# A change to a kernel

A Trainium2 kernel in raw Bass. Each change is traced through the code before it is run; then its result is given, and at the end why.

## The inputs

From the reference program:

~~~python
D_MODEL = 1024
BATCH = 1
SEQ = 512
DEPTH = 2
HEAD_DIM = 64
N_HEADS = 16
D_MIX = N_HEADS * HEAD_DIM
N_HEADS_A = 8
N_KV_A = 2
WINDOW = 128
N_HEADS_B = 4
MOBA_BLOCK = 256
MOBA_TOPK = 3
N_HEADS_C = 4
C_KV_LATENT = 128
N_IDX_HEADS = 4
IDX_DIM = 64
DSA_TOPK = 256
D_FF = 2816
N_BUCKETS = 32
MAX_DISTANCE = 128
RMS_EPS = 1e-6
Q_BLOCK = 128
A_Q = N_HEADS_A * HEAD_DIM
A_KV = N_KV_A * HEAD_DIM
B_QKV = N_HEADS_B * HEAD_DIM
C_Q = N_HEADS_C * HEAD_DIM
C_QIDX = N_IDX_HEADS * IDX_DIM
COL_SIZES = (A_Q, A_KV, A_KV, B_QKV, B_QKV, B_QKV, C_Q, C_KV_LATENT, C_QIDX, IDX_DIM, N_IDX_HEADS)
D_IN = A_Q + 2 * A_KV + 3 * B_QKV + C_Q + C_KV_LATENT + C_QIDX + IDX_DIM + N_IDX_HEADS
N_A_LAYERS = DEPTH // 2
N_B_LAYERS = DEPTH - N_A_LAYERS
A_HEADS = 8
A_HEAD_DIM = D_MODEL // A_HEADS // 2
B_HEADS = 16
B_HEAD_DIM = D_MODEL // B_HEADS
CONV_WIDTH = 3
SUBLN_EPS = 1e-5
NEG_INF = -1e30
_drawn_inputs = setup_inputs
def setup_inputs(seed=0):
    out = dict(first_inputs(seed))
    for name, value in second_inputs(seed + 1).items():
        if name != "x":
            out[name + "_2"] = value
    return out
def setup_inputs(seed=0):
    import zlib
    import numpy as np
    out = dict(_drawn_inputs(seed))
    spreads = {}
    factors = {'a_lam_q1_2': 3.794, 'a_lam_k1_2': 3.22, 'b_f_2': 25.896, 'b_norm_pre_2': 6.304}
    for name, (base, spread) in spreads.items():
        noise = np.random.default_rng([zlib.crc32(name.encode()), seed]).standard_normal(out[name].shape)
        drawn = base * np.exp(spread * noise) if base else spread * noise
        out[name] = __import__('jax').numpy.asarray(drawn.astype(out[name].dtype))
    for name, factor in factors.items():
        out[name] = (out[name] * factor).astype(out[name].dtype)
    return out
~~~

## The kernel

This version passes the check below. Parts that the changes do not touch are left out, as marked.

~~~python
import math
from contextlib import ExitStack
import numpy as np
import concourse.bass as bass
from concourse import mybir
T, D, F, P = 512, 1024, 2816, 128
DEPTH, HD = 2, 64
KT, NT = D // P, T // P
FB = F // P
HALVES = 2
FH = FB // HALVES
BUCKETS, MAX_DIST, WINDOW = 32, 128, 128
# ... lines 13 to 15 left out
SCALE = HD ** -0.5
RMS_EPS, SUBLN_EPS = 1e-6, 1e-5
MASKED = -1e30
# ... lines 19 to 22 left out
PACK = P * NT * (NT + 1) // 2
LAMBDA_INIT = 0.8 - 0.6 * math.exp(0.0)
QP, KA, KB, CKV, QI, KI, VA, VB = 0, 8, 9, 11, 12, 14, 15, 16
W_IN_COLS = {KA: 4, KB: 8, KB + 1: 9, CKV: 14, QI: 15, QI + 1: 16, KI: 17, VA: 5, VB: 10, VB + 1: 11} | {
    QP + p: b for p, b in enumerate((0, 1, 2, 3, 6, 7, 12, 13))}
W_IN_ORDER = [KI, QI, QI + 1, CKV, KA, VA, VB, VB + 1, KB, KB + 1] + [QP + p for p in range(8)]
MIX_Q = 10
KI_COLS = D_IN - W_IN_COLS[KI] * P
FG_ROW, FG_COLS = 96, 112
# ... lines 32 to 37 left out
def off(i):
    return P * i * (i + 1) // 2
WIDE = dict(phases=[[(3, 0)], [(2, 0), (0, 3 * P)], [(1, 0)]], tiles=[slice(3, 4), slice(0, 3, 2), slice(1, 2)],
            groups=[(0,), (1, 3), (2,)], turn_at={0: 0, 1: 0, 3: T - P, 2: 0},
            slot_at={0: 0, 1: T, 3: 2 * T - P, 2: 2 * T}, spans=[(0, T), (T, T), (2 * T, 2 * P)],
            parts=[[0, 1], [2, 3], [4, 5]])
NARROW = dict(phases=[[(3, 0), (2, NEAR)], [(1, 0), (0, NEAR)], []], tiles=[slice(2, 4), slice(0, 2), None],
              groups=[(0, 2), (1, 3)], turn_at={0: 0, 2: NEAR, 1: 0, 3: NEAR},
# ... lines 46 to 51 stand in the diff
    plan = dict(NARROW if narrow else WIDE, narrow=narrow, sparse=stage.startswith("mix") and not early)
    plan["act_groups"] = range(len(plan["groups"])) if early else (0, 2)
    plan["pool_tiles"] = range(NT) if early else (0, 1)
    pieces = [[(x, i, at) for x in range(2) for i, at in part] for part in plan["phases"]]
    plan["pieces"] = pieces
    plan["before"] = [sum(len(q) for q in pieces[:ph]) for ph in range(len(pieces) + 1)]
# ... lines 58 to 60 left out
        plan[key] = [ph for ph in plan["used"]
                     if any((i in plan["pool_tiles"]) == pool for i, _ in plan["phases"][ph])]
# ... lines 63 to 76 left out
def program(nc, A, out, stages):
# ... lines 78 to 80 left out
    UNIT, BASE = [], {}
# ... lines 82 to 90 left out
        BASE[name] = len(UNIT)
        UNIT.extend(UNITS[kind(name)])
    MIX = {n: i for i, n in enumerate(n for n in stages if n[:3] == "mix")}
# ... lines 94 to 136 left out
    JOB, HEAD, OUTB, VT_FIRST = {}, {}, {}, {}
# ... lines 138 to 142 left out
    PLAN = {(n, p): pair_plan(n, p) for n in stages if n[:3] in ("mix", "fox") for p in range(NP)}
# ... lines 144 to 166 left out
    with ctx:
# ... lines 168 to 173 left out
        def put(name, shape, at=None, dt=f32):
# ... lines 175 to 193 left out
        proj = put("proj", [P, 24, T], big_at)
# ... lines 195 to 200 left out
        k_sp = put("k_sp", [P, T], val_at + 4 * 7 * T)
# ... lines 202 to 213 left out
        score = put("score", [P, PACK], score_at)
# ... lines 215 to 243 left out
        v_sp_t = put("v_sp_t", [P, T], big_at + 4 * 23 * T)
# ... lines 245 to 273 left out
        bank = [ctx.enter_context(nc.psum_tensor(f"bank{i}", [P, T], f32)) for i in range(8)]
# ... lines 275 to 278 left out
        STATB, OUT = bank[2], bank[7]
# ... lines 280 to 285 left out
        Q_RING = 3
# ... lines 287 to 301 left out
        t_ready, hhi_ready, h_ready = sem("t_ready"), sem("hhi_ready"), sem("h_ready")
# ... lines 303 to 310 left out
        idxw_turned, dots_ready, rel_ready, score_ready = (sem("idxw_turned"), sem("dots_ready"), sem("rel_ready"),
                                                           sem("score_ready"))
        score_masked, pen_ready = sem("score_masked"), sem("pen_ready")
        ckvn_ready, kvup_done, kv_ready = sem("ckvn_ready"), sem("kvup_done"), sem("kv_ready")
        vt_turned, vt_ready = sem("vt_turned"), sem("vt_ready")
        s_ready, s_biased, p_ready, sink_ready = sem("s_ready"), sem("s_biased"), sem("p_ready"), sem("sink_ready")
# ... lines 317 to 331 left out
        def softmax_job(stage, n):
            if stage.startswith("mix"):
                lo = HD * (n % 2)
# ... lines 335 to 342 left out
            if stage == "diff":
                h, lo = n // 2, HD * (n % 2)
                return dict(q=proj[lo:lo + HD, h, :], k=proj[lo:lo + HD, KT + h, :], window=False,
                            bias=lambda i, h=h: bias_diff[:, h, T - P * (i + 1):T])
            lo = HD * (n % 2)
            return dict(q=proj[lo:lo + HD, 2 * KT + n // 2 % Q_RING, :], k=proj[lo:lo + HD, n // 2, :], window=False, decay=n,
                        bias=lambda i: causal[:, T - P * (i + 1):T])
        def keys(job, i):
            first = P * max(0, i - 1) if job["window"] else 0
# ... lines 352 to 367 left out
        gain_at, at = {}, 0
# ... lines 369 to 384 left out
        BEFORE = {b: a for a, b in NEXT.items()} | {stages[0]: None}
# ... lines 386 to 389 left out
        def wait_x(eng, stage, k):
            if stage is None:
                eng.wait_ge(bank_free[k % 2], k // 2 + 1)
            elif stage in X_FIRST:
                eng.wait_ge(x_done, X_FIRST[stage] + k + 1)
            else:
# ... lines 396 to 404 stand in the diff
            def load(c, src, j=None):
                nk, cols = UNIT[c]
                if c >= 2:
                    sp.wait_ge(lo_ready, c - 1 if j is None else c - 1 + 2 * j)
# ... lines 409 to 413 left out
            def ff(name, up_a, up_b, down):
                for hf in range(HALVES):
                    c = BASE[name] + 30 * hf
                    first = hf * FH * P
# ... lines 418 to 456 left out
            for name in stages:
# ... lines 458 to 462 left out
                elif kind(name) == "mix":
                    w = kview(A["w_in"], l)
                    for i, b in enumerate(W_IN_ORDER):
                        cb = W_IN_COLS[b]
# ... lines 467 to 485 left out
        def _(pool):
# ... lines 487 to 492 left out
            chain(nc.gpsimd.affine_select(out=ident[:, :], in_=ident[:, :], compare_op=ALU.not_equal, fill=1.0,
                                          base=0, pattern=[[-1, P]], channel_multiplier=1))
# ... lines 495 to 549 left out
            def low(c):
                pool.wait_ge(lo_ready, c)
                pool.wait_ge(hi_ready, c + 1)
                nc.gpsimd.tensor_tensor(w_lo[c % 2][:, 0:KT, :], raw[c % 2][:, 0:KT, :],
                                        w_hi[c % 2][:, 0:KT, :].bitcast(f32), ALU.subtract).then_inc(lo_ready, 1)
            store_bias_rows()
            before = None
            for name in stages:
                if name in POOL_SUM:
                    sum_squares(lambda k: wait_x(pool, before, k), xres)
                if name in MIX:
                    if MIX[name] == 0:
# ... lines 562 to 578 stand in the diff
                    if MIX:
                        pool.wait_ge(s_biased, NT * JOB[name])
                    spread_bias(bias_diff[:, :, :], 2, T)
                    for v in range(KT):
                        normalise(name, v)
                if name == "fox":
                    pool.wait_ge(o_ready, OUTB["fox"])
                    chain(nc.gpsimd.memset(causal[:, :], 0.0))
                    chain(nc.gpsimd.affine_select(out=causal[:, :], in_=causal[:, :], compare_op=ALU.is_ge,
                                                  fill=MASKED / SCALE, base=T - P, pattern=[[-1, T]],
                                                  channel_multiplier=1))
# ... lines 590 to 592 left out
                    for h in range(16):
                        row, col = 32 * (h % 4), h // 4
                        for n, part in enumerate(fparts):
                            to, r = (decay_q, row + n) if n < 2 else (decay_k, row + n)
                            pool.dma_start(to[r:r + 1, col, :],
                                           part[FG_ROW + h:FG_ROW + h + 1, :]).then_inc(decay_in, 16)
# ... lines 599 to 610 left out
                before = name
        @block.scalar
        def _(act):
            def hi(c, j=0, also=None):
                if c >= len(UNIT):
                    return
                nk, cols = UNIT[c]
                if also is not None:
                    act.wait_ge(*also)
                if c >= 2:
                    act.wait_ge(mm_done, c - 1 + 2 * j)
                act.wait_ge(raw_full[c % 2], 16 * (c // 2 + 1) + 16 * j)
                nc.scalar.activation(w_hi[c % 2][:, 0:nk, 0:cols], raw[c % 2][:, 0:nk, 0:cols],
                                     ACT.Copy).then_inc(hi_ready, 1)
# ... lines 625 to 631 left out
            def h_high(name, k):
# ... lines 633 to 640 left out
                nc.scalar.activation(h_hi[:, k, :], xres[:, k, :], ACT.Copy, scale=gain(g, l, k)).then_inc(hhi_ready, 1)
# ... lines 642 to 731 left out
            def conv_ff(name):
# ... lines 733 to 736 left out
                for hf in range(HALVES):
                    c = BASE[name] + 30 * hf
                    cv = CV[name] + FH * hf
                    lead = 2 if hf == 0 else 1
# ... lines 741 to 773 left out
            def turn_value(stage, g, dst):
                act.wait_ge(vt_turned, VT_FIRST[stage] + g + 1)
                w = dst.shape[2]
                nc.scalar.activation(dst, TURN[g % 2][:, 0:NT * w].rearrange("p (b w) -> p b w", w=w),
                                     ACT.Copy).then_inc(vt_ready, 1)
            def exps(stage, n):
# ... lines 780 to 783 left out
                for i in range(NT):
                    act.wait_ge(s_biased, NT * g + i + 1)
# ... lines 786 to 788 left out
            def probs_out(stage, v):
                g = HEAD[stage] + v
                for n, (b, *_) in enumerate(TURN_GROUPS):
# ... lines 792 to 795 left out
                    nc.scalar.activation(probs_t[:, SLOT_AT[b]:SLOT_AT[b] + w], TURN[n][:, 0:w],
                                         ACT.Copy).then_inc(pt_odd if n == 1 else pt_even, 1)
            def head_out(stage, v):
                act.wait_ge(pv_done, HEAD[stage] + v + 1)
                nc.scalar.activation(proj[:, v, :], OUT[:, :], ACT.Copy)
                nc.scalar.activation(proj[:, KT + v, :], OUT[:, :], ACT.Square).then_inc(o_sq, 1)
            def pair_exps(stage, p, ph):
                plan = PLAN[stage, p]
                first = NT * (JOB[stage] + 2 * p) + plan["before"][ph]
                for j, (x, i, _) in enumerate(plan["pieces"][ph]):
                    n = 2 * p + x
                    g, w = JOB[stage] + n, keys(softmax_job(stage, n), i)[1]
                    if p >= 2:
                        act.wait_ge(pt_turned, TURNED[stage, p - 2] + len(PLAN[stage, p - 2]["groups"]) * (x + 1))
                    act.wait_ge(s_biased, first + j + 1)
# ... lines 811 to 814 left out
                if plan["narrow"] and ph in plan["used"]:
                    act.wait_ge(sinkin_ready, HA * MIX[stage] + 2 * p + ph + 1)
                    both = sink_e[:, pair_rows(stage, p), plan["tiles"][ph]]
                    nc.scalar.activation(both, both, ACT.Exp).then_inc(sink_ready, 1)
            def pair_turned(stage, p, part):
                plan = PLAN[stage, p]
                for s in plan["parts"][part]:
# ... lines 822 to 827 left out
                    nc.scalar.activation(PROBS_T2[kind(stage)][x][:, at:at + w], TURN[s % 2][:, 0:w],
                                         ACT.Copy).then_inc(pt_even, 1)
            def pair_out(stage, p):
                act.wait_ge(pv_done, HEAD[stage] + 2 * p + 2)
                nc.scalar.activation(O_HI[kind(stage)][p], OUT[:, :], ACT.Copy).then_inc(ohi_ready, 1)
            def pair_slots(stage, q0):
                for p in range(-1, NP):
                    nxt = p + 1 < NP
                    if p >= 1:
                        pair_out(stage, p - 1)
                    for part in range(3):
                        if p >= 0:
# ... lines 840 to 847 stand in the diff
                nc.scalar.activation(proj[:, KT + v, :], OUT[:, :], ACT.Identity, bias=sub_eps[:, 0:1],
                                     scale=1.0).then_inc(sub_out, 1)
            def sub_sqrt(v):
                act.wait_ge(sub_inv, v + 1)
                nc.scalar.activation(proj[:, KT + v, :], proj[:, KT + v, :], ACT.Sqrt).then_inc(sub_root, 1)
            def sub_high(v):
                act.wait_ge(sub_norm, v + 1)
                nc.scalar.activation(h_hi[:, v, :], proj[:, 2 * KT + v, :], ACT.Copy).then_inc(ohi_ready, 1)
# ... lines 856 to 876 left out
            for k in range(0, KT, 2):
                act.wait_ge(x_turned, k + 1)
                nc.scalar.activation(xres[:, k, :], bank[0][:, :], ACT.Copy).then_inc(bank_free[0], 1)
# ... lines 880 to 882 left out
            nc.scalar.activation(gains[:, :], bank[5][:, 0:P], ACT.Copy).then_inc(rows_out, 1)
# ... lines 884 to 896 left out
            def token_spread():
                act.wait_ge(sum_ready, 1)
                nc.scalar.activation(rstd[:, :], STATB[:, :], ACT.Copy).then_inc(rstd_ready, 1)
            def channel_rows():
                act.wait_ge(rows_turned, 1 + 2 * DEPTH)
                nc.scalar.activation(g_few[:, :], bank[7][:, FEW_AT:FEW_AT + DEPTH + 1], ACT.Copy).then_inc(rows_out, 1)
                for i in range(2 * DEPTH):
                    nc.scalar.activation(conv[:, i // 2, 2 * (i % 2):2 * (i % 2) + 2, :],
                                         bank[7][:, 4 * FB * i:4 * FB * (i + 1)].rearrange("p (c j) -> p c j", c=2),
                                         ACT.Copy).then_inc(rows_out, 1)
                for r, (_, _, heads) in enumerate(TABLES):
                    for a, w in ((0, T), (1, P)):
                        act.wait_ge(tab_mm, 2 * len(TABLES))
                        nc.scalar.activation(brow[r][0:heads, T * a:T * a + w], TABLE_OUT[r][a][0:heads, :],
                                             ACT.Copy).then_inc(tab_row, 1)
                act.wait_ge(lam_ready, 1)
                nc.scalar.activation(lam_e[:, :], lam_e[:, :], ACT.Exp).then_inc(lam_ready, 1)
            for name in stages:
# ... lines 915 to 931 left out
                if name not in SQUARED:
                    hi(c + 3)
                if kind(name) == "ffn":
                    gated_ff(name)
# ... lines 936 to 942 stand in the diff
                            wait_evacuated(act, c + i)
                            if cb == KA:
                                nc.scalar.activation(k_swap[0:HD, :], proj[HD:P, KA, :], ACT.Copy)
                            nc.scalar.activation((k_idx if cb == KI else k_swap)[HD:P, :], proj[0:HD, cb, :],
                                                 ACT.Copy).then_inc(shifted, 1)
                        if cb == CKV:
# ... lines 949 to 971 stand in the diff
                elif kind(name) == "diff":
                    for i in range(2, 3 * KT):
                        hi(c + i + 2)
                    for g in range(KT):
                        turn_value(name, g, v_all[:, :, P * g:P * (g + 1)])
# ... lines 977 to 1007 left out
            for t in range(NT):
                for a in range(2):
                    act.wait_ge(y_turned, 2 * t + a + 1)
                    nc.scalar.activation(ytok[:, t, T * a:T * (a + 1)], bank[3 + 2 * (t % 2) + a][:, :],
                                         ACT.Copy).then_inc(y_out, 1)
        @block.vector
        def _(dve):
# ... lines 1015 to 1021 left out
            def lo(c, j=0):
                if c >= len(UNIT):
                    return
                nk, cols = UNIT[c]
                dve.wait_ge(hi_ready, c + 1 + 2 * j)
                nc.vector.tensor_tensor(w_lo[c % 2][:, 0:nk, 0:cols], raw[c % 2][:, 0:nk, 0:cols],
                                        w_hi[c % 2][:, 0:nk, 0:cols].bitcast(f32), ALU.subtract).then_inc(lo_ready, 1)
# ... lines 1029 to 1033 left out
            def h_low(name, k):
                g, l = PRE_GAIN[name]
                dve.wait_ge(hhi_ready, KT * PRE[name] + k + 1)
                nc.vector.scalar_tensor_tensor(h_lo[:, k, :], xres[:, k, :], gain(g, l, k), h_hi[:, k, :].bitcast(f32),
                                               ALU.mult, ALU.subtract).then_inc(h_ready, 1)
            def half_low(name, k, half):
# ... lines 1040 to 1045 left out
                nc.vector.scalar_tensor_tensor(h_lo[:, k, tok], xres[:, k, tok], gain(g, l, k), h_hi[:, k, tok].bitcast(f32),
                                               ALU.mult, ALU.subtract).then_inc(h_ready if half else h_first, 1)
# ... lines 1048 to 1098 left out
            def divided(c, dst, j=0, rows=slice(0, P)):
                dve.wait_ge(mm_done, c + 1 + 2 * j)
                nc.vector.tensor_tensor(dst, result(c)[rows, :], rstd[rows, :], ALU.mult).then_inc(bank_free[c % 2], 1)
# ... lines 1102 to 1162 left out
            def conv_ff(name):
                l = int(name[-1])
                for hf in range(HALVES):
                    c = BASE[name] + 30 * hf
                    a0, cv = FF[name] + FH * hf, CV[name] + FH * hf
                    def taps(dst, src, ch, count):
                        dve.wait_ge(tap_ready, count)
                        nc.vector.scalar_tensor_tensor(dst[:, 1:T], src[:, 0:T - 1], conv[:, l, 1, DS(ch, 1)],
                                                       dst[:, 1:T], ALU.mult, ALU.add).then_inc(conv_step, 1)
                        dve.wait_ge(conv_step, count)
                        nc.vector.scalar_tensor_tensor(dst[:, 2:T], src[:, 0:T - 2], conv[:, l, 0, DS(ch, 1)],
                                                       dst[:, 2:T], ALU.mult, ALU.add).then_inc(conv_done, 1)
                    lead = 2 if hf == 0 else 1
# ... lines 1176 to 1199 left out
                    for j in range(lead):
                        pair(j, first=(j == 0))
                    with dve.Fori(lead, FH - 1) as j:
                        pair(j)
# ... lines 1204 to 1213 stand in the diff
                    if h < HI - 1:
                        chain(ins)
                ins.then_inc(score_ready, 1)
# ... lines 1217 to 1226 stand in the diff
                        nc.vector.tensor_scalar(pen[:, off(t):off(t + 1)], tile, TAKEN / 2, LEFT_OUT, ALU.is_gt,
                                                ALU.mult).then_inc(pen_ready, 1)
            def bias_max(stage, n):
                job, g = softmax_job(stage, n), JOB[stage] + n
                if n == 0:
                    dve.wait_ge(tab_back, 16 * (3 if MIX else 1))
                for i in range(NT):
# ... lines 1234 to 1237 left out
                    nc.vector.tensor_tensor_reduce(biased[:, off(i):off(i) + w], SCORES[i][:, 0:w], job["bias"](i), -SCALE,
                                                   -TAKEN, ALU.add, ALU.min, nmax[:, g % 4, i:i + 1]).then_inc(s_biased, 1)
            def invert_sums(stage, v):
                dve.wait_ge(p_ready, NT * (JOB[stage] + 2 * v + 1))
# ... lines 1242 to 1247 left out
            def difference(v):
                m = 2 * (v % 2)
                a, b = PROBS["diff"][m:m + 2]
                dve.wait_ge(p_ready, NT * (JOB["diff"] + 2 * v + 2))
# ... lines 1252 to 1259 left out
            def pair_max(stage, p, ph):
                plan = PLAN[stage, p]
                first = NT * (JOB[stage] + 2 * p) + plan["before"][ph]
                if p == 0 and ph == 0 and stage in MIX:
                    dve.wait_ge(tab_back, 32)
                for j, (x, i, at) in enumerate(plan["pieces"][ph]):
# ... lines 1266 to 1268 left out
                    if p:
                        same = PLAN[stage, p - 1]["narrow"] == plan["narrow"]
                        dve.wait_ge(p_ready, first + j + 1 - 2 * NT if same else NT * (JOB[stage] + 2 * p))
                    dve.wait_ge(pair_ready, PAIR_AT[stage, p] + 2 * ph + x + 1)
                    floor = nsinks[:, MIX[stage], n:n + 1] if plan["narrow"] else -TAKEN
# ... lines 1274 to 1282 stand in the diff
                plan = PLAN[stage, p]
                if ph not in plan["used"]:
                    return
                both = (slice(0, P), pair_rows(stage, p), plan["tiles"][ph])
                dve.wait_ge(p_ready, NT * (JOB[stage] + 2 * p) + plan["before"][ph + 1])
                if plan["narrow"]:
                    dve.wait_ge(sink_ready, HA * MIX[stage] + 2 * p + ph + 1)
                    chain(nc.vector.tensor_tensor(psum_r[both], psum_r[both], sink_e[both], ALU.add))
                nc.vector.reciprocal(recip[both], psum_r[both]).then_inc(recip_ready, 1)
                if ph in plan["dve"]:
                    dve.wait_ge(recip_ready, INVERTED[stage, p] + plan["used"].index(ph) + 1)
# ... lines 1294 to 1315 left out
            def pair_slots(stage, q0, rounds):
                for p in range(-1, NP):
                    nxt = p + 1 < NP
                    if p >= 1:
                        pair_low(stage, p - 1)
                    if nxt:
                        pair_max(stage, p + 1, 0)
                    if p >= 0:
# ... lines 1324 to 1346 stand in the diff
                nc.vector.reciprocal(proj[:, KT + v, :], proj[:, KT + v, :]).then_inc(sub_inv, 1)
            def sub_normalise(v):
                dve.wait_ge(sub_root, v + 1)
                nc.vector.scalar_tensor_tensor(proj[:, 2 * KT + v, :], proj[:, v, :], g_sub, proj[:, KT + v, :],
# ... lines 1351 to 1403 left out
            for name in stages:
# ... lines 1405 to 1429 left out
                elif kind(name) == "mix":
                    l = MIX[name]
                    done = [0]
                    def rounds_to(n):
                        if n > done[0]:
                            topk_rounds(name, done[0], n)
# ... lines 1436 to 1452 stand in the diff
                                                           ALU.mult, ALU.mult).then_inc(ckvn_ready, 1)
                        if i in ROUNDS:
                            rounds_to(ROUNDS[i])
                    pair_slots(name, c + MIX_Q, slot_rounds)
                    dve.wait_ge(lo_ready, c + MIX_Q + NP + 2)
                    output_gemm(c + MIX_Q + NP, "add", name)
# ... lines 1459 to 1466 left out
                elif kind(name) == "fox":
                    z, e, u, cq, ck = (t[FG_ROW:FG_ROW + 16, :] for t in fgate)
                    for i in range(1 + 2 * KT):
# ... lines 1470 to 1492 left out
                        if i == 11:
                            high, low, minus_high, minus_low = (t[FG_ROW:FG_ROW + 16, :] for t in fparts)
# ... lines 1495 to 1497 left out
                            nc.vector.tensor_scalar(minus_low, low.bitcast(f32), -1.0, None, ALU.mult).then_inc(fg_ready, 1)
# ... lines 1499 to 1509 left out
        def _(pe):
            def gemm(c, x_hi, x_lo, ready, count, j=0, release=False):
# ... lines 1512 to 1516 left out
                for k in range(nk):
                    pe.wait_ge(ready, count + k + 1)
# ... lines 1519 to 1524 left out
            def gemm_blocks(c, blocks, x_hi, x_lo, ready, count):
                for k in blocks:
                    if k == 0:
                        pe.wait_ge(lo_ready, c + 1)
                        pe.wait_ge(bank_free[c % 2], XT_USES + c // 2)
                    pe.wait_ge(ready, count + k + 1)
                    for n, (w, x) in enumerate(((w_hi, x_hi), (w_hi, x_lo), (w_lo, x_hi))):
                        mm = nc.tensor.matmul(bank[c % 2][:, :], w[c % 2][:, k, :], x[k],
                                              start=(k == 0 and n == 0), stop=(k == KT - 1 and n == 2))
                    if k == KT - 1:
                        mm.then_inc(mm_done, 1)
# ... lines 1536 to 1563 left out
            def gemm_halves(name, c, count):
                before = BEFORE[name]
# ... lines 1566 to 1656 left out
            def turn_value(stage, g, src, width, rows):
                if g >= 2:
                    pe.wait_ge(vt_ready, VT_FIRST[stage] + g - 1)
                for b in range(NT):
                    mm = nc.tensor.transpose(TURN[g % 2][:, width * b:width * (b + 1)], src[:, P * b:P * (b + 1)],
                                             ident[rows, rows])
                mm.then_inc(vt_turned, 1)
            def scores(stage, n):
                job, g = softmax_job(stage, n), JOB[stage] + n
                for i in range(NT):
                    first, w = keys(job, i)
                    if g:
                        pe.wait_ge(s_biased, NT * (g - 1) + i + 1)
                    nc.tensor.matmul(SCORES[i][:, 0:w], job["q"][:, P * i:P * (i + 1)], job["k"][:, first:first + w],
                                     start=True, stop=True).then_inc(s_ready, 1)
            def sub_sums(v):
                pe.wait_ge(o_sq, v + 1)
                nc.tensor.matmul(OUT[:, :], mean_p[:, :], proj[:, KT + v, :], start=True, stop=True).then_inc(sub_sum, 1)
# ... lines 1675 to 1686 left out
            def values(stage, v):
# ... lines 1688 to 1691 left out
                for b in range(NT):
                    at = SLOT_AT[b]
                    mm = nc.tensor.matmul(OUT[:, P * b:T], head_values(stage, v, b), probs_t[:, at:at + T - P * b],
                                          start=(b == 0), stop=(b == NT - 1))
                mm.then_inc(pv_done, 1)
# ... lines 1697 to 1706 stand in the diff
                    for x, job in enumerate(jobs):
                        mm = nc.tensor.matmul(PAIR_S[x][:, at:at + w], job["q"][:, P * i:P * (i + 1)],
                                              job["k"][:, first:first + w], start=True, stop=alone)
                        if alone and i == part[-1][0]:
# ... lines 1711 to 1745 left out
            def pair_values(stage, p):
# ... lines 1747 to 1754 left out
                for b in range(NT):
                    at = plan["slot_at"][b]
                    if plan["narrow"] and b:
                        before = plan["slot_at"][b - 1] + P
                        for x in range(2):
                            nc.tensor.matmul(OUT[HD * x:HD * (x + 1), P * b:P * (b + 1)], head_values(stage, 2 * p + x, b - 1),
                                             turned[x][:, before:before + P], start=True, stop=False)
                    to = slice(P * b, P * (b + 1) if plan["narrow"] else T)
                    for x in range(2):
                        mm = nc.tensor.matmul(OUT[HD * x:HD * (x + 1), to], head_values(stage, 2 * p + x, b),
                                              turned[x][:, at:at + to.stop - to.start], start=(b == 0),
                                              stop=(plan["narrow"] or b == NT - 1))
# ... lines 1767 to 1774 stand in the diff
                    for part in range(3):
                        if p + 1 < NP:
                            if part == 0:
                                wait_evacuated(pe, q0 + p + 1)
# ... lines 1779 to 1788 stand in the diff
                    if p >= 0:
                        pair_values(stage, p)
                gemm_blocks(q0 + NP + 1, range(5, 7), *of_heads)
                gemm_blocks(q0 + NP, range(7, KT), *of_heads)
                gemm_blocks(q0 + NP + 1, range(7, KT), *of_heads)
# ... lines 1794 to 1829 left out
            H_HI, H_LO, A_HI, A_LO = ([t[:, k, :] for k in range(n)]
                                      for t, n in ((h_hi, KT), (h_lo, KT), (act_hi, FH), (act_lo, FH)))
            for name in stages:
# ... lines 1833 to 1837 left out
                if kind(name) in ("ffn", "conv"):
                    for hf in range(HALVES):
# ... lines 1840 to 1846 left out
                        first = 0 if hf else 3 if kind(name) == "conv" else 2
# ... lines 1848 to 1855 left out
                        elif kind(name) == "conv":
                            gemm_two(c + 2 * FH, A_HI, A_LO, act_ready, FF[name] + FH * hf)
                            gemm_pairs(c + 2 * FH, KT, A_HI, A_LO, act_ready, FF[name] + FH * hf, first=1)
                        else:
                            gemm_pairs(c + 30 * hf + 2 * FH, KT, A_HI, A_LO, act_ready, FF[name] + FH * hf)
                elif kind(name) == "mix":
# ... lines 1862 to 1868 stand in the diff
                            pe.wait_ge(shifted, 2 * l + 1)
                            for t in range(1, NT):
                                mm = nc.tensor.transpose(OUT[:, HI * (t - 1):HI * t], proj[HD:KI_COLS, KI, P * t:P * (t + 1)],
                                                         ident[HD:KI_COLS, HD:KI_COLS])
# ... lines 1873 to 1882 stand in the diff
                                                      proj[0:HD, KI, 0:w] if r == 0 else k_idx[HD:P, 0:w],
                                                      start=True, stop=True)
                            mm.then_inc(dots_ready, 1)
                        if i == 6:
                            stat_of_squares("ckv_" + name, [sq[0][:, :]])
                        if i in (8, 9, MIX_Q):
                            b = VA + i - 8
                            pe.wait_ge(rel_ready, 3 * (l + 1))
                            wait_evacuated(pe, c + i - 3)
                            turn_value(name, i - 8, proj[:, b, :], P, every)
                        if i == 8:
                            pe.wait_ge(ckvn_ready, l + 1)
                            pe.wait_ge(score_ready, 3 * l + 1)
                            nc.tensor.matmul(OUT[:, :], w_kvup[:, l, :], ckv_n[:, :],
                                             start=True, stop=True).then_inc(kvup_done, 1)
                    pe.wait_ge(kv_ready, l + 1)
                    turn_value(name, 3, v_sp_t[HD:P, :], HD, slice(HD, P))
                    wait_evacuated(pe, c + MIX_Q - 1)
# ... lines 1901 to 1963 left out
~~~

## The check

Each version is built for the chip and then run in the instruction-level simulator with its race detector on. The run must end, and the outputs must be finite and agree with the reference within bounds. A version can fail by a data race, a semaphore race, a deadlock, NaN or inf, wrong values, a read of memory that it has not written, or a refusal by the build. The simulator fills memory that was never written with NaN and refuses most reads of bytes that still belong to an earlier tile.

## Change 1, to the kernel above

~~~diff
--- before.py
+++ after.py
@@ -46,6 +46,7 @@
               slot_at={0: 0, 2: NEAR, 1: 2 * NEAR, 3: 3 * NEAR}, spans=[(0, 2 * NEAR), (2 * NEAR, 2 * NEAR - P)],
               parts=[[0, 1], [2, 3], []])
 NP = KT
+T_ORDER = [3, 2, 1]
 def pair_plan(stage, p):
     narrow = stage.startswith("mix") and p < HA // 2
     early = stage.startswith("mix") and p < (HA + HB) // 2
@@ -396,9 +397,11 @@
                 wait_evacuated(eng, out_units[stage] + k)
         FEW_AT = 4 * FB * 2 * DEPTH
         TABLE_OUT = [(bank[(5, 3, 4)[r]][:, 0:T], bank[6][:, P * r:P * (r + 1)]) for r in range(len(TABLES))]
-        POOL_LOW = range(4, MIX_Q + NP + 2)
-        ROUNDS = {5: 2, 6: 3, 7: 3, 8: 8, 9: 13, 10: 18}
-        SLOT_ROUNDS = [22, 26, 30, 34, 40, 48]
+        POOL_LOW = range(8, MIX_Q + NP + 2)
+        ROUNDS = {5: 1, 6: 3, 7: 3, 8: 6, 9: 9, 10: 12, 11: 15}
+        SLOT_ROUNDS = [18, 22, 26, 30, 34, 41, 48]
+        def lead(stage):
+            return 3 if stage in MIX else 2
         block = ctx.enter_context(nc.Block())
         @block.sync
         def _(sp):
@@ -562,17 +565,18 @@
                         pool.wait_ge(tab_dram, 16 * 8 * len(TABLES))
                         spread_bias(bias_win[:, :, :], 0, NEAR)
                         spread_bias(bias_far[:, :, :], 1, T)
-                    for i in range(4, MIX_Q + 2):
+                    for j, t in enumerate(T_ORDER):
+                        if j == 2:
+                            low(BASE[name] + POOL_LOW[0])
+                        pool.wait_ge(score_ready, 3 * MIX[name] + j + 1)
+                        own = score[:, off(t) + P * t:off(t + 1)]
+                        nc.gpsimd.affine_select(out=own, in_=own, compare_op=ALU.is_ge, fill=MASKED, base=0,
+                                                pattern=[[-1, P]], channel_multiplier=1).then_inc(score_masked, 1)
+                    for i in range(POOL_LOW[0] + 1, MIX_Q + lead(name)):
                         low(BASE[name] + i)
-                        t = i - 5
-                        if 1 <= t < NT:
-                            pool.wait_ge(score_ready, 3 * MIX[name] + t)
-                            own = score[:, off(t) + P * t:off(t + 1)]
-                            nc.gpsimd.affine_select(out=own, in_=own, compare_op=ALU.is_ge, fill=MASKED, base=0,
-                                                    pattern=[[-1, P]], channel_multiplier=1).then_inc(score_masked, 1)
                     for p in range(NP):
-                        if MIX_Q + p + 2 in POOL_LOW:
-                            low(BASE[name] + MIX_Q + p + 2)
+                        if MIX_Q + p + lead(name) in POOL_LOW:
+                            low(BASE[name] + MIX_Q + p + lead(name))
                         pair_scale(name, p)
                 if name == "diff":
                     pool.wait_ge(tab_dram, 16 * 8 * len(TABLES))
@@ -840,8 +844,8 @@
                             pair_turned(stage, p, part)
                         if nxt:
                             pair_exps(stage, p + 1, part)
-                        if part == 0 and p + 3 <= NP + 1:
-                            hi(q0 + p + 3)
+                        if part == 0 and p + 1 + lead(stage) <= NP + 1:
+                            hi(q0 + p + 1 + lead(stage))
                 pair_out(stage, NP - 1)
             def sub_mean(v):
                 act.wait_ge(sub_sum, v + 1)
@@ -936,7 +940,7 @@
                 elif kind(name) == "mix":
                     l = MIX[name]
                     values = [v_win[:, :, :], v_blk[:, :, 0:P], v_blk[:, :, P:2 * P], v_sp[:, :, :]]
-                    for i, cb in enumerate(W_IN_ORDER[0:MIX_Q]):
+                    for i, cb in enumerate(W_IN_ORDER[0:MIX_Q + 1]):
                         if i >= 2:
                             hi(c + i + 2)
                         if cb in (KI, KA):
@@ -949,23 +953,23 @@
                             wait_evacuated(act, c + i)
                             nc.scalar.activation(sq[0][:, :], proj[:, CKV, :], ACT.Square).then_inc(sq_ready, 1)
                         if i in (3, 4, 5):
-                            t = i - 2
-                            w = P * (t + 1)
-                            act.wait_ge(dots_ready, 3 * l + t)
-                            if t > 1:
-                                act.wait_ge(score_ready, 3 * l + t - 1)
+                            j = i - 3
+                            w = P * (T_ORDER[j] + 1)
+                            act.wait_ge(dots_ready, 3 * l + j + 1)
+                            if j:
+                                act.wait_ge(score_ready, 3 * l + j)
                             for h in range(HI):
                                 ins = nc.scalar.activation(rel[:, h, 0:w], DOTS[h][:, 0:w], ACT.Relu, scale=SCALE)
                             ins.then_inc(rel_ready, 1)
                         if i == 6:
                             root("ckv_" + name, P)
-                        if i in (8, 9):
+                        if i in (8, 9, 10):
                             turn_value(name, i - 8, values[i - 8])
-                    act.wait_ge(kvup_done, l + 1)
-                    nc.scalar.activation(k_sp[0:HD, :], OUT[0:HD, :], ACT.Copy)
-                    nc.scalar.activation(k_sp[HD:P, :], OUT[0:HD, :], ACT.Copy)
-                    nc.scalar.activation(v_sp_t[HD:P, :], OUT[HD:P, :], ACT.Copy).then_inc(kv_ready, 1)
-                    turn_value(name, 2, values[2])
+                        if i == 9:
+                            act.wait_ge(kvup_done, l + 1)
+                            nc.scalar.activation(k_sp[0:HD, :], OUT[0:HD, :], ACT.Copy)
+                            nc.scalar.activation(k_sp[HD:P, :], OUT[0:HD, :], ACT.Copy)
+                            nc.scalar.activation(v_sp_t[HD:P, :], OUT[HD:P, :], ACT.Copy).then_inc(kv_ready, 1)
                     turn_value(name, 3, values[3])
                     pair_slots(name, c + MIX_Q)
                     down_parts(c + MIX_Q + NP, name)
@@ -1204,10 +1208,11 @@
                     pair(FH - 1)
                     act_low(a0 + FH, FH - 1)
                     output_gemm(c + 2 * FH, "set" if hf == 0 else "sum", None, halves=hf == 1)
-            def index_scores(name, t):
-                l, w = MIX[name], P * (t + 1)
+            def index_scores(name, j):
+                l, t = MIX[name], T_ORDER[j]
+                w = P * (t + 1)
                 dst = score[:, off(t):off(t + 1)]
-                dve.wait_ge(rel_ready, 3 * l + t)
+                dve.wait_ge(rel_ready, 3 * l + j + 1)
                 chain(nc.vector.tensor_scalar(dst, rel[:, 0, 0:w], w_idx[:, t, 0:1], None, ALU.mult))
                 for h in range(1, HI):
                     ins = nc.vector.scalar_tensor_tensor(dst, rel[:, h, 0:w], w_idx[:, t, h:h + 1], dst, ALU.mult, ALU.add)
@@ -1217,10 +1222,10 @@
             def topk_rounds(name, first, last):
                 per = TOPK // 8
                 for n in range(first, last):
-                    t, r = 1 + n // per, n % per
+                    t, r = T_ORDER[n // per], n % per
                     tile = score[:, off(t):off(t + 1)]
                     if r == 0:
-                        dve.wait_ge(score_masked, 3 * MIX[name] + t)
+                        dve.wait_ge(score_masked, 3 * MIX[name] + n // per + 1)
                     chain(nc.vector.max(top8[:, :], tile))
                     chain(nc.vector.match_replace(tile, top8[:, :], tile, TAKEN))
                     if r == per - 1:
@@ -1274,9 +1279,11 @@
                     nc.vector.tensor_tensor_reduce(BIASED2[kind(stage)][x][:, off(i):off(i) + w], PAIR_S[x][:, at:at + w],
                                                    job["bias"](i), -SCALE, floor, ALU.add, ALU.min,
                                                    nmax[:, g % 4, i:i + 1]).then_inc(s_biased, 1)
+            def pair_sinks(stage, p, ph):
+                plan = PLAN[stage, p]
                 if plan["narrow"] and ph in plan["used"]:
                     both = (slice(0, P), pair_rows(stage, p), plan["tiles"][ph])
-                    dve.wait_ge(s_biased, first + len(plan["pieces"][ph]))
+                    dve.wait_ge(s_biased, NT * (JOB[stage] + 2 * p) + plan["before"][ph + 1])
                     nc.vector.tensor_tensor(sink_e[both], nmax[both], sinks2[:, MIX[stage], 2 * p:2 * p + 2, :],
                                             ALU.add).then_inc(sinkin_ready, 1)
             def pair_sums(stage, p, ph):
@@ -1324,23 +1331,27 @@
                         pair_turned(stage, p, 0)
                     if p + 3 <= NP + 1 and stage not in MIX:
                         lo(q0 + p + 3)
+                    rounds(p, 0)
                     if nxt:
+                        pair_sinks(stage, p + 1, 0)
                         pair_max(stage, p + 1, 1)
                         pair_sums(stage, p + 1, 0)
+                        pair_sinks(stage, p + 1, 1)
                     if p >= 0:
                         pair_turned(stage, p, 1)
-                    rounds(p, 0)
+                    if stage in MIX and 0 <= p < NP - 2:
+                        divided(q0 + p + 2, proj[:, QP + p + 2, :])
+                    rounds(p, 1)
                     if nxt:
                         pair_max(stage, p + 1, 2)
                         pair_sums(stage, p + 1, 1)
                     if p >= 0:
                         pair_turned(stage, p, 2)
-                    rounds(p, 1)
+                    rounds(p, 2)
                     if nxt:
                         pair_sums(stage, p + 1, 2)
-                    if p + 2 < NP:
-                        at = QP + p + 2 if stage in MIX else 2 * KT + (p + 2) % Q_RING
-                        divided(q0 + p + 2, proj[:, at, :])
+                    if stage not in MIX and p + 2 < NP:
+                        divided(q0 + p + 2, proj[:, 2 * KT + (p + 2) % Q_RING, :])
                 pair_low(stage, NP - 1)
             def sub_invert(v):
                 dve.wait_ge(sub_out, v + 1)
@@ -1436,17 +1447,20 @@
                             done[0] = n
                     def slot_rounds(p, part):
                         if p + 1 < len(SLOT_ROUNDS):
-                            rounds_to((done[0] + SLOT_ROUNDS[p + 1] + 1) // 2 if part == 0 else SLOT_ROUNDS[p + 1])
-                    for i, cb in enumerate(W_IN_ORDER[0:MIX_Q + 1]):
+                            left = max(1, (2 if p + 2 == len(SLOT_ROUNDS) else 3) - part)
+                            rounds_to(done[0] + -(-(SLOT_ROUNDS[p + 1] - done[0]) // left))
+                    for i, cb in enumerate(W_IN_ORDER[0:MIX_Q + 2]):
                         cols = slice(0, UNIT[c + i][1])
                         divided(c + i, proj[cols, cb, :], 0, cols)
+                        if i >= 2 and c + i + 2 < c + POOL_LOW[0]:
+                            lo(c + i + 2)
                         if i == 4:
                             dve.wait_ge(idxw_turned, l + 1)
                             chain(nc.vector.tensor_scalar(w_idx[:, 1:NT, :],
                                                           OUT[:, 0:HI * (NT - 1)].rearrange("p (t h) -> p t h", h=HI),
                                                           HI ** -0.5, None, ALU.mult))
                         if i in (4, 5, 6):
-                            index_scores(name, i - 3)
+                            index_scores(name, i - 4)
                         if i == 7:
                             invert("ckv_" + name)
                             nc.vector.scalar_tensor_tensor(ckv_n[:, :], proj[:, CKV, :], g_ckv[:, l:l + 1], rstd2[:, :],
@@ -1697,10 +1711,10 @@
             def pair_scores(stage, p, ph):
                 plan = PLAN[stage, p]
                 pe.wait_ge(s_biased, NT * (JOB[stage] + 2 * p) + plan["before"][ph])
-                if plan["sparse"]:
-                    pe.wait_ge(pen_ready, (NT - 1) * (MIX[stage] + 1))
                 part = plan["phases"][ph]
                 for i, at in part:
+                    if plan["sparse"] and i:
+                        pe.wait_ge(pen_ready, (NT - 1) * MIX[stage] + T_ORDER.index(i) + 1)
                     jobs = [softmax_job(stage, 2 * p + x) for x in range(2)]
                     first, w = keys(jobs[0], i)
                     alone = "decay" not in jobs[0] and not (plan["sparse"] and i)
@@ -1767,8 +1781,11 @@
                         if b == NT - 1:
                             mm.then_inc(pv_done, 1)
             FILL = [range(0, 3), range(3, 6), range(6, KT)]
-            LAST_FILL = {NP - 2: [(0, range(0, 3)), (0, range(3, 5)), (0, range(5, 6))],
-                         NP - 1: [(1, range(0, 3)), (1, range(3, 5)), (0, range(6, 7))]}
+            LAST_FILL = {2: {NP - 2: [(0, range(0, 3)), (0, range(3, 5)), (0, range(5, 6))],
+                             NP - 1: [(1, range(0, 3)), (1, range(3, 5)), (0, range(6, 7))]},
+                         3: {NP - 3: [(0, range(0, 2)), (0, range(2, 4)), (0, range(4, 5))],
+                             NP - 2: [(1, range(0, 2)), (1, range(2, 4)), (0, range(5, 6))],
+                             NP - 1: [(1, range(4, 5)), (0, range(6, 7)), (0, range(0, 0))]}}
             def pair_slots(stage, q0, count):
                 of_heads = (O_HI[kind(stage)], O_LO[kind(stage)], o_ready, OUTB[stage])
                 for p in range(-1, NP):
@@ -1779,10 +1796,10 @@
                             pair_scores(stage, p + 1, part)
                         if p >= 0:
                             pair_turn(stage, p, part)
-                        if p + 2 < NP:
-                            gemm_blocks(q0 + p + 2, FILL[part], H_HI, H_LO, h_ready, count)
+                        if p + lead(stage) < NP:
+                            gemm_blocks(q0 + p + lead(stage), FILL[part], H_HI, H_LO, h_ready, count)
                         else:
-                            s, blocks = LAST_FILL[p][part]
+                            s, blocks = LAST_FILL[lead(stage)][p][part]
                             gemm_blocks(q0 + NP + s, blocks, *of_heads)
                     if p == 0:
                         pe.wait_ge(vt_ready, VT_FIRST[stage] + (KT if stage == "fox" else 4))
@@ -1862,7 +1879,7 @@
                     l = MIX[name]
                     first_units(name, c, h0)
                     every = slice(0, P)
-                    for i in range(2, MIX_Q + 1):
+                    for i in range(2, MIX_Q + 2):
                         gemm(c + i, H_HI, H_LO, h_ready, h0)
                         if i == 3:
                             wait_evacuated(pe, c)
@@ -1873,10 +1890,10 @@
                             mm.then_inc(idxw_turned, 1)
                             wait_evacuated(pe, c + 2)
                         if 3 <= i <= 5:
-                            t = i - 2
+                            t = T_ORDER[i - 3]
                             w = P * (t + 1)
-                            if t > 1:
-                                pe.wait_ge(rel_ready, 3 * l + t - 1)
+                            if i > 3:
+                                pe.wait_ge(rel_ready, 3 * l + i - 3)
                             for h in range(HI):
                                 r = HD * (h % 2)
                                 mm = nc.tensor.matmul(DOTS[h][:, 0:w], proj[r:r + HD, QI + h // 2, P * t:P * (t + 1)],
~~~

### Trace

1. The hunks in diff order.
 - `T_ORDER = [3, 2, 1]` is a new module constant.
 - `POOL_LOW` starts at 8 instead of 4. `ROUNDS` and `SLOT_ROUNDS` are re-spread, and `lead(stage)` is 3 for mix, otherwise 2.
 - Pool: masking of `score` follows T_ORDER, with `low(c+8)` inside it and later lows shifted by `lead`.
 - Act, slots: `hi` runs one unit further ahead.
 - Act, projection: the loop runs to i=10, the `rel` tiles are reordered, and the `kv` copies and third `turn_value` move into the loop.
 - DVE: `index_scores` and `topk_rounds` are indexed by T_ORDER.
 - DVE: `pair_sinks` is split from `pair_max`.
 - DVE slots: three `rounds` calls, and the mix `divided` moves up.
 - DVE projection: i runs to 11, with `lo` added for c+4 to c+7.
 - PE: per-tile `pen_ready` waits, `LAST_FILL` by lead, gemm loop to 11, reordered `DOTS`.

2. Is every weight unit split exactly once, in order? Act gives `hi(c+i+2)` for i=2..10, so c+4..c+12. Slots give `hi(q0+p+4)`: p=-1 is c+13, and the guard `p+1+lead <= NP+1` ends at p=5, c+19. DVE `lo` covers i=2..5, c+4..c+7. Pool gives c+8 inside the mask loop, `range(9, 13)` gives c+9..c+12, and `MIX_Q + p + 3` gives c+13..c+19 for p=0..6; p=7 yields 20, outside the range. No gap and no duplicate.
 `lo_ready` now passes from DVE to Pool at c+8. `pool.wait_ge(lo_ready, c)` there demands every earlier increment. The way back is `dve.wait_ge(lo_ready, c + MIX_Q + NP + 2)`, which is kept. A semaphore race is closed.

3. Can a split overwrite a weight buffer in use? `hi(u)` waits `mm_done >= u-1`, so unit u-2 has finished; both `lo` and `low` wait `hi_ready` of u. `low` reads all KT blocks and columns; only KI, unit c, has 68 columns, and DVE handles that. Closed.

4. Does the start of the projection lock? PE gemm(c+4) needs `hi(c+4)` (Act i=2, after unit c+2) and `lo(c+4)` (DVE i=2, after `divided(c+2)`). PE at i=3 waits for c+2 evacuated, which precedes that `lo`. DVE i=3 `lo(c+5)` needs `hi(c+5)`, the first line of Act i=3, requiring gemm(c+3).
 DVE i=4 waits `rel_ready` 1; Act i=3 gives it on `dots_ready` 1. Act i=4 wants `score_ready` 1, given by DVE i=4, whose `lo(c+6)` only needs Act's first line at i=4. At i=5 the same pattern holds with counts 2. DVE i=6 needs `rel_ready` 3, issued by Act i=5 after score 2. No cycle appears.

5. Pool: mask j=0 waits score 1, j=1 waits 2, then `low(c+8)` needs `lo(c+7)` (DVE i=5) and `hi(c+8)` (Act i=6, after gemm(c+6)). Act reaches i=6 after score 2, not 3. Then j=2 waits score 3 from DVE i=6. ROUNDS gives one round at i=5, requiring `score_masked` 1, which Pool provides before `low(c+8)`. No lock.

6. Do the reordered tiles read the right bytes? PE, Act, DVE and Pool all use T_ORDER[j] for j=0,1,2. The first trip has t=3, w=512: PE writes `DOTS[h][:, 0:512]`, Act fills `rel[:, h, 0:512]`, DVE writes `score` columns 768..1279. For the next trip PE waits `rel_ready` 1 before rewriting DOTS, and Act waits `score_ready` 1 before rewriting `rel`. The last, t=1, uses 256 columns. All columns read are written.

7. Top-k: `SLOT_ROUNDS` and its predecessor both end at 48 for three tiles, so per is 16 if the prior layout was complete; the line defining TOPK is left out. Tile 3 takes rounds 0-15, tile 2 16-31, tile 1 32-47. Slot p=-1 advances 15→16→17→18. At p=5, done is 41: `left` is 2, so 45, then `left` is 1, so 48, then nothing.

8. Is pen ready when PE wants it? Sparse pairs begin at p=(HA+HB)//2, that is 6, scored in PE slot 5. Phase 0 (tile 3) needs `pen_ready` 1, given in slot -1. Phase 1 (tiles 2, 0) needs 2 for tile 2, given after round 31 in slot 3. Phase 2 (tile 1) needs 3, given by `rounds(5, 1)`, which DVE issues before `pair_max(6, 2)`. That DVE program order avoids a cycle, since 48 is reached in part 1, not part 2.

9. `pen` columns 768..1279 are now written in slot -1, far earlier than before. Could they overlay live data? The placement of `pen` is left out, so nothing printed shows an overlap.

10. GEMM fill with lead 3: PE slot p computes q0+p+3, p=-1..4, units q0+2..q0+7; q0 and q0+1 come from the loop to 11. Bank reuse: q0+p+3 needs q0+p+1 evacuated, done by DVE in slot p-1 (`divided(q0+p+2)`); the first two are evacuated at i=10 and 11. DVE slot p waits for q0+p+2, computed in PE slot p-1. DVE's last is p=5, q0+7.
 LAST_FILL[3]: s=0 blocks 0-1, 2-3, 4 in slot 5; 5 in slot 6; 6 in slot 7; 7 after. s=1 gets 0-1, 2-3 in slot 6, 4 in slot 7, then 5-6 and 7. Each block appears once and ascending, and unit 18 finishes before 19, so `mm_done` keeps its order. s=1 begins after q0+7 is evacuated in DVE slot 5. Block 4 in slot 5 needs `pair_low(4)`, the first act of DVE slot 5, after `pair_values(4)`. Closed.

11. Sinks: Act `pair_exps(p+1, 0)` waits `sinkin_ready`, now given after DVE `pair_turned(p, 0)` and `rounds(p, 0)`. Could DVE wait on Act there? Act's own `pair_turned(p, 0)` stands before its exps, so TURN drains. `pair_sums(p+1, 0)` follows `pair_sinks(p+1, 0)`, so its `sink_ready` can arrive. The new s_biased count is `before[ph+1]`, equal to the old `first + len(pieces)`. For the first pair these are 4 and 8. Closed.

12. Values: Act i=9 does turn 1, then the `kv` copies; i=10 does `hi(c+12)`, then turn 2. The old order was the same `kv` then turn 2. `hi(c+12)` needs gemm(c+10), which PE issues before its third turn. PE waits `kv_ready` only after the loop, and kvup is issued at PE i=8. No cycle. `OUT` is read by DVE for `w_idx` before score 1, for which kvup waits.

13. Fox: `lead` is 2 and LAST_FILL[2] holds the old table. `rounds(p, 2)` is a new call; the fox argument is left out, and it already receives a part. The inner `lead = 2 if hf == 0 else 1` lines sit inside `conv_ff`, so they shadow locally only.

14. No fault follows from the printed lines. The riskiest access is PE's phase-2 read of `pen` tile 1 in slot 5, closed by `pe.wait_ge(pen_ready, (NT - 1) * MIX[stage] + T_ORDER.index(i) + 1)` with `rounds(p, 1)` placed before `pair_max(stage, p + 1, 2)`. What remains is unseen placement of `pen`. The forecast is a pass.

Verdict before the run: it passes the check (chance of passing: 84 in 100).

### Result

The version passed the check. It also gave the right result on a Trainium2 chip.

## Why change 1 passed

A near version deadlocked:

~~~text
DeadlockException: Deadlock detected!
simulate(): machine quiescent with 46 timeline(s) still parked — deadlock:
  core 0 I-11330: parked on SemWait { wait: SyncWait { sync_type: semaphore, id: 159, ant_name: Some("pen_ready"), wait_mode: sem_ge_imm, wait_value: Some(3), wait_reg: None }, receive_overhead_ns: 29 }
  core 0 I-1294: parked on SemWait { wait: SyncWait { sync_type: semaphore, id: 178, ant_name: Some("recip_ready"), wait_mode: sem_ge_imm, wait_value: Some(16), wait_reg: None }, receive_overhead_ns: 35 }
~~~

From that version to this one:

~~~diff
--- before.py
+++ after.py
@@ -1448,5 +1448,6 @@
                     def slot_rounds(p, part):
                         if p + 1 < len(SLOT_ROUNDS):
-                            rounds_to(done[0] + -(-(SLOT_ROUNDS[p + 1] - done[0]) // (3 - part)))
+                            left = max(1, (2 if p + 2 == len(SLOT_ROUNDS) else 3) - part)
+                            rounds_to(done[0] + -(-(SLOT_ROUNDS[p + 1] - done[0]) // left))
                     for i, cb in enumerate(W_IN_ORDER[0:MIX_Q + 2]):
                         cols = slice(0, UNIT[c + i][1])
~~~

The place that could most easily break is the last top-k rounds against pair 6, the first sparse pair. For tile 1, PE runs `pe.wait_ge(pen_ready, (NT - 1) * MIX[stage] + T_ORDER.index(i) + 1)`, a wait for 3, in phase 2 of slot 5. DVE in slot 5 issues `rounds(p, 1)`, then `pair_max(stage, p + 1, 2)`, which waits for those scores, then `rounds(p, 2)`. Round 48 must therefore fall in part 0 or 1.

`left = max(1, (2 if p + 2 == len(SLOT_ROUNDS) else 3) - part)` ensures it: from 41, part 0 reaches 45 and part 1 reaches 48.

The near version divided by `(3 - part)`: 41 went to 44, 46 and only in part 2 to 48. DVE then sat in `pair_max`, PE at `pen_ready` 3, each needing the other; the message shows I-11330 parked on exactly that value. The `recip_ready` 16 wait of I-1294 is likely a follower, since no reciprocal comes from a parked DVE.

The kernel before the change reached 48 rounds in slot 4, its last `SLOT_ROUNDS` entry, before PE needed any sparse penalty. The rule comes from the code: an increment must not stand behind, on its own engine, a wait that needs it.

The trace in hindsight. The forecast was right. Step 8 decided it: it placed "48 is reached in part 1, not part 2" before `pair_max` and named the cycle this avoids, the very one the near version met. Step 7 recounts correctly as 41, 45, 48.

Step 7 took 16 rounds a tile on a condition, because the definition of `TOPK` is left out; the pass fits it, since 48 rounds must give three `pen_ready` increments and keep the index into `T_ORDER` in range. Step 9 left the placement of `pen` open; the simulator found no race or foreign read there. Step 13 relied on the unprinted fox argument, and no fault showed.

To carry over. When a producer's rounds are spread over slots that also hold waits on its consumer, compute the last slot's split by hand and check that the final increment is issued before the wait that depends on it.
